# A change to a kernel

A Trainium2 kernel in raw Bass. Each change is traced through the code before it is run; then its result is given, and at the end why.

## The inputs

From the reference program:

~~~python
D_MODEL = 1024
BATCH = 1
SEQ = 512
DEPTH = 2
CHUNK = 64
D_RWKV = D_MODEL // 2
HEAD_SIZE = 64
N_HEADS = D_RWKV // HEAD_SIZE
D_DECAY_LORA = max(32, int(round(1.8 * D_MODEL ** 0.5 / 32)) * 32)
D_AAA_LORA = max(32, int(round(1.8 * D_MODEL ** 0.5 / 32)) * 32)
D_MV_LORA = max(32, int(round(0.7 * D_MODEL ** 0.5 / 32)) * 32)
D_GATE_LORA = max(32, int(round(0.6 * D_MODEL ** 0.8 / 32)) * 32)
D_POOL = D_MODEL // 2
POOL_WINDOWS = (2, 4, 8, 16)
N_POOL_GROUPS = len(POOL_WINDOWS)
POOL_GROUP = D_POOL // N_POOL_GROUPS
D_FF = ((8 * D_MODEL // 3 + 255) // 256) * 256
N_SHIFT = 3 * D_RWKV + D_DECAY_LORA + D_AAA_LORA + D_GATE_LORA
N_IN = N_SHIFT + D_POOL + 2 * D_MODEL
N_MOD = 6 * D_MODEL
EPS_RMS = 1e-6
EPS_GN = 64e-5
GRID_W = 64
PLE_DIM = 256
EPS = 1e-6
GLA_HEADS = 4
GLA_DK = 128
GLA_DV = 256
GLA_KEY = GLA_HEADS * GLA_DK
GLA_VAL = GLA_HEADS * GLA_DV
GLA_RANK = 16
GLA_TAU = 16.0
GLA_CHUNK = 64
ATTN_HEADS = 8
ATTN_KV_HEADS = 2
HEAD_DIM = 128
def setup_inputs(seed=0):
    out = dict(first_inputs(seed))
    for name, value in second_inputs(seed + 1).items():
        if name != "x":
            out[name + "_2"] = value
    return out
def setup_inputs(seed=0):
    import zlib
    import numpy as np
    out = dict(_drawn_inputs(seed))
    spreads = {}
    factors = {'mu_v': 2.956,
     'w_up': 4.793,
     'a0': 4.62,
     'v0': 5.582,
     'lnx_b': 8.0,
     'g_q_norm_2': 8.0,
     'g_k_norm_2': 8.0}
    for name, (base, spread) in spreads.items():
        noise = np.random.default_rng([zlib.crc32(name.encode()), seed]).standard_normal(out[name].shape)
        drawn = base * np.exp(spread * noise) if base else spread * noise
        out[name] = __import__('jax').numpy.asarray(drawn.astype(out[name].dtype))
    for name, factor in factors.items():
        out[name] = (out[name] * factor).astype(out[name].dtype)
    return out
~~~

## The kernel

This version passes the check below. Parts that the changes do not touch are left out, as marked.

~~~python
from contextlib import ExitStack
import numpy as np
import concourse.bass as bass
from concourse import mybir
F32 = mybir.dt.float32
F32R = mybir.dt.float32r
ALU = mybir.AluOpType
ACT = mybir.ActivationFunctionType
AX = mybir.AxisListType
P = 128
T = 512
NCH = T // P
D = 1024
DT = D // P
DEPTH = 2
SLAB = 16
D_R = 512
ZPAD = 8
RT = D_R // P
HEAD = 64
NH = D_R // HEAD
HID = 2816
HT = HID // P
HALF = HT // 2
# ... lines 25 to 30 left out
GDV = 256
# ... lines 32 to 34 left out
LEVELS = (1, 2, 4, 8, 16, 32, 64)
# ... lines 36 to 50 left out
NCOL = 2 * W1C + 8 + 2 * W2C
K_ID, K_ONES, K_HEADS, K_ROT, K_STRICT, K_INCL, K_INCLREV, K_LEVEL = 0, 1, 2, 3, 4, 5, 6, 7
# ... lines 53 to 55 left out
class Signals:
    def __init__(self, nc, ctx, known):
        self.nc, self.ctx, self.known = nc, ctx, known
        self.sems, self.count, self.at = {}, {}, {}
    def sem(self, name):
        if name not in self.sems:
            self.sems[name] = self.ctx.enter_context(self.nc.semaphore(name))
            self.count[name] = 0
        return self.sems[name]
    def passed(self, name, key=None, by=1):
        self.sem(name)
        self.count[name] += by
        if key is not None:
            self.at[(name, key)] = self.count[name]
# ... lines 70 to 76 stand in the diff
        place = [nc.sbuf_base + (-nc.sbuf_base) % 64]
        def fixed(name, shape, dt=F32):
            o = place[0]
            place[0] += (int(np.prod(shape[1:])) * 4 + 31) // 32 * 32
            return nc.alloc_sbuf_tensor_at(name, shape, dt, offset=o)
# ... lines 82 to 87 left out
        col = fixed("col", [P, NCOL])
        kst = fixed("kst", [P, NK, P])
        inv_cnt = fixed("inv_cnt", [P, 4, 16])
        sml = fixed("sml", [P, 4, 512])
# ... lines 92 to 102 stand in the diff
            o = arena + int(kb * 1024)
            assert o + int(np.prod(shape[1:])) * 4 <= nc.sbuf_usable_end, name
            return nc.alloc_sbuf_tensor_at(name, shape, dt, offset=o)
# ... lines 106 to 120 left out
        mt = [ar(f"mt{g}", 68 + 2 * g, [P, 4, P]) for g in range(2)]
        mi = [ar(f"mi{g}", 72 + 2 * g, [P, 4, P]) for g in range(2)]
        gm = [ar(f"gm{g}", 76 + 2 * g, [P, 4, P]) for g in range(2)]
# ... lines 124 to 137 left out
        yb_hi = ar("yb_hi", 16, [P, 4, T], F32R)
        yb_lo = ar("yb_lo", 24, [P, 4, T], F32R)
        mx_lo = ar("mx_lo", 0, [P, DT, T], F32R)
        mx_hi = ar("mx_hi", 68, [P, DT, T], F32R)
        ssq = ar("ssq", 86, [P, T])
        sqt = ar("sqt", 88, [P, T])
        diag = ar("diag", 90, [P, NCH, P])
        nt = ar("nt", 92, [P, T])
        sq_ = [ssq, sqt]
# ... lines 147 to 155 stand in the diff
        rope_t = ar("rope_t", 0, [P, 2, T])
# ... lines 157 to 176 left out
        gate_st2 = ar("gate_st2", 0, [P, T])
# ... lines 178 to 203 left out
        slabs = []
        slab_end = {}
        jobs = {}
# ... lines 207 to 213 stand in the diff
            kind, l, m = job
# ... lines 215 to 217 left out
        sem, count, passed = sig.sem, sig.value, sig.passed
        def done(job):
            pool, n, _, _ = jobs[job]
            return sem(f"{pool}_done"), n + 1
        def bank_of(job):
            return psum[jobs[job][2]]
        def bank_read(job):
            return sem(f"bank{jobs[job][2]}_read")
        def turn(job):
# ... lines 227 to 232 stand in the diff
            seen = set()
            def begin(name, pool):
                n = used[pool]
                first, banks = BANKS[pool]
                b, uses = first + n % banks, n // banks
                if uses:
                    pe.wait_ge(sem(f"bank{b}_read"), uses)
                else:
                    sem(f"bank{b}_read")
                used[pool] += 1
                jobs[name] = (pool, n, b, uses)
                return psum[b]
            def done_sem(name):
                return sem(f"{jobs[name][0]}_done")
            def close(name):
                closed[name] = len(closed)
                for s in touched:
                    slab_end[s] = done(name)
                touched.clear()
# ... lines 252 to 278 left out
            def group(members, ready):
                banks = [begin(name, "lin") for name, _, _, _ in members]
                for k in range(DT):
                    pe.wait_ge(sem(ready(k)[0]), count(*ready(k)))
                    seen.add(ready(k))
                    for (name, matrix, l, m), bank in zip(members, banks):
# ... lines 285 to 288 left out
                        if k == DT - 1:
                            ins.then_inc(done_sem(name), 1)
# ... lines 291 to 294 left out
            def fill(n):
                for at in range(side["at"], min(side["at"] + n, DT * len(side["jobs"]))):
# ... lines 297 to 305 left out
                    if k == DT - 1:
# ... lines 307 to 326 stand in the diff
                    pe.wait_ge(sem(ready[0]), count(*ready))
                pe.matmul(bank[:], kst[:, which, :], src, start=True, stop=True).then_inc(done_sem(name), 1)
                close(name)
# ... lines 330 to 355 left out
            def wkv_chunk(l, c):
# ... lines 357 to 385 left out
                for v in range(1, len(LEVELS)):
                    last = v == len(LEVELS) - 1
                    for g in range(2):
# ... lines 389 to 396 left out
                        ins.then_inc(done_sem(name), 1)
                        close(name)
                    for g in range(2):
# ... lines 400 to 402 left out
                        if not last:
# ... lines 404 to 418 stand in the diff
                name = ("w0", l, c)
                bank = begin(name, "aux")
# ... lines 421 to 429 left out
                ins.then_inc(done_sem(name), 1)
# ... lines 431 to 435 left out
                for g in range(2):
                    pe.wait_ge(*moved(("mamt", l, c, g, len(LEVELS) - 1)))
# ... lines 438 to 444 left out
                if c < NCH - 1:
# ... lines 446 to 452 left out
                    ins.then_inc(done_sem(name), 1)
# ... lines 454 to 463 left out
                ins.then_inc(done_sem(name), 1)
# ... lines 465 to 473 stand in the diff
                for d in range(RT):
                    for name, rows, ready in ((("zw", l, d), slice(0, 64), ("tanh_ready", l)),
# ... lines 476 to 478 left out
                        pe.matmul(bank[:], sml[rows, 0, d * P:(d + 1) * P], wa[rows, :],
                                            start=True, stop=True).then_inc(done_sem(name), 1)
                        close(name)
                    if l:
                        name = ("zv", l, d)
                        bank = begin(name, "aux")
                        pe.wait_ge(sem("ps_ready"), count("ps_ready", (l, M_GLV)))
# ... lines 486 to 503 stand in the diff
                side_jobs([(("p", l, M_POOL + d), "w_in", l, M_POOL + d) for d in range(4)]
                          + [((n, l, m), "w_in", l, m0 + m) for m in range(DT) for n, m0 in (("ga", M_GA), ("gb", M_GB))])
# ... lines 506 to 508 left out
                for d in range(RT):
# ... lines 510 to 517 left out
                    pe.matmul(bank[:], sml[0:32, 2, d * P:(d + 1) * P], gl_s[0:32, 1, :],
                                        start=False, stop=True).then_inc(done_sem(name), 1)
                    close(name)
                for d in range(4):
# ... lines 522 to 524 left out
                    pe.matmul(bank[:], sml[:, 3, d * P:(d + 1) * P], zp[:, d, 16:528],
                                        start=True, stop=True).then_inc(done_sem(name), 1)
                    close(name)
                fill(4 * DT * (2 * DT + 4))
                for m in range(DT):
                    projection(("pa", l, m), "proj_a", l, m, lambda i: ("split_ready", ("ya", l, i)),
                               kt=RT, hi=ya_hi, lo=ya_lo)
                    projection(("pb", l, m), "proj_b", l, m, lambda i: ("split_ready", ("yb", l, i)),
                               kt=4, hi=yb_hi, lo=yb_lo)
# ... lines 534 to 539 stand in the diff
                for f in range(2):
                    for m in range(HALF):
                        mm = f * HALF + m
                        if mm > 1:
# ... lines 544 to 552 stand in the diff
                                   kt=HALF, hi=hid_hi, lo=hid_lo, k0=f * HALF)
            for l in range(DEPTH):
                block1(l)
            norm_sum(("nf", 0))
            def token_major(name, l, matrix, m0):
# ... lines 558 to 560 left out
                for t in range(NCH):
# ... lines 562 to 570 left out
                    ins.then_inc(done_sem(name + (t,)), 1)
# ... lines 572 to 650 left out
            def block2(l):
# ... lines 652 to 728 left out
                for f in range(2):
                    for m in range(HALF):
                        mm = f * HALF + m
# ... lines 732 to 751 left out
        def _(act):
            af = act.activation
            def load_small(l, which):
                act.dma_start(sml[:], small[l + 2 * which]).then_inc(sem("small_in"), 16)
                passed("small_in", (("b1", "b2")[which], l), by=16)
# ... lines 757 to 763 stand in the diff
            act.wait_ge(sem("c_ready"), passed("c_ready", 0))
            load_small(0, 0)
            act.wait_ge(sem("eps_ready"), count("eps_ready", 0))
            def col1(l, name, i):
                o = l * W1C + C1[name] + i
                return col[:, o:o + 1]
# ... lines 770 to 806 left out
            def gates_before(job, stage):
                while stored[0] < len(side_order) and closed[side_order[stored[0]]] < closed[job]:
                    gate = side_order[stored[0]]
                    act.wait_ge(*done(gate))
                    if stored[0]:
                        act.wait_ge(sem("gate_out"), 16 * stored[0])
                    ins = af(stage[:], bank_of(gate)[:], ACT.Copy if gate[0] == "p" else ACT.Sigmoid)
                    ins.then_inc(bank_read(gate), 1)
                    act.wait_ge(bank_read(gate), turn(gate))
                    act.dma_start(spilled(gate), stage[:]).then_inc(sem("gate_out"), 16)
                    passed("gate_out", gate, by=16)
                    stored[0] += 1
# ... lines 819 to 829 left out
            def block1(l):
# ... lines 831 to 928 left out
                act.wait_ge(sem("split_ready"), count("split_ready", ("ya", l, RT - 1)))
                for d in range(4):
                    job = ("pool", l, d)
                    if d >= 2:
                        act.wait_ge(sem("split_ready"), count("split_ready", ("yb", l, d - 2)))
# ... lines 934 to 940 left out
                for m in range(DT):
                    if m >= 2:
                        act.wait_ge(sem("split_ready"), count("split_ready", ("mx", l, m - 2)))
# ... lines 944 to 949 stand in the diff
                for f in range(2):
                    for m in range(HALF):
                        mm = f * HALF + m
                        job = (tag + "g", l, mm)
                        if mm >= 2:
                            act.wait_ge(sem("split_ready"), count("split_ready", (hid, l, (mm - 2) // HALF, (mm - 2) % HALF)))
                        act.wait_ge(*done(job))
                        af(hs[mm % 2][:, 0, :], bank_of(job)[:], ACT.Silu).then_inc(bank_read(job), 1)
# ... lines 958 to 962 left out
            def gla_in(l, h):
# ... lines 964 to 976 left out
                if h >= 2:
                    act.wait_ge(sem("split_ready"), count("split_ready", ("go", l, 2 * (h - 2) + 1)))
                for j in range(2):
# ... lines 980 to 982 left out
                    af(sg[h % 2][:, j, :], bank_of(job)[:], ACT.Silu).then_inc(bank_read(job), 1)
                    act.wait_ge(bank_read(job), turn(job))
            def gla_decay(l, h):
                flat = lambda t: t[:].rearrange("p c t -> p (c t)")
# ... lines 987 to 995 left out
                for i in range(2):
# ... lines 997 to 1002 stand in the diff
                    af(la[i][:], ln[i][:], ACT.Exp, scale=s).then_inc(sem("scalar_step"), 1)
# ... lines 1004 to 1055 left out
                act.wait_ge(sem("split_ready"), count("split_ready", ("go", l, DT - 1)))
# ... lines 1057 to 1093 left out
                act.wait_ge(sem("split_ready"), count("split_ready", ("ao", l, DT - 1)))
# ... lines 1095 to 1105 left out
                        act.wait_ge(sem("split_ready"), count("split_ready", ("h2", l, (mm - 2) // HALF, (mm - 2) % HALF)))
# ... lines 1107 to 1134 left out
        def _(dve):
            tt, ts, stt = dve.tensor_tensor, dve.tensor_scalar, dve.scalar_tensor_tensor
# ... lines 1137 to 1142 left out
                    ins.then_inc(sem("vector_step"), 1)
                    dve.wait_ge(sem("vector_step"), passed("vector_step"))
            dve.wait_ge(sem("const_in"), 64)
            def col1(l, name, i, n=1):
                o = l * W1C + C1[name] + i
                return col[:, o:o + n]
# ... lines 1149 to 1152 left out
                dve.tensor_copy(hi, src).then_inc(sem("vector_step"), 1)
                dve.wait_ge(sem("vector_step"), passed("vector_step"))
                tt(lo, src, hi.bitcast(F32), ALU.subtract).then_inc(sem("split_ready"), 1)
                dve.wait_ge(sem("split_ready"), passed("split_ready", key))
            def square_sum(src, first, key=None):
                if first:
                    tt(ssq[:], src, src, ALU.mult).then_inc(sem("vector_step"), 1)
                    dve.wait_ge(sem("vector_step"), passed("vector_step"))
                else:
                    tt(sqt[:], src, src, ALU.mult).then_inc(sem("vector_step"), 1)
                    dve.wait_ge(sem("vector_step"), passed("vector_step"))
# ... lines 1164 to 1168 left out
                        ins.then_inc(sem("vector_step"), 1)
                        dve.wait_ge(sem("vector_step"), passed("vector_step"))
            def inv_root(job, buf):
                dve.wait_ge(*moved(job))
                dve.reciprocal(buf, buf).then_inc(sem("vector_step"), 1)
                dve.wait_ge(sem("vector_step"), passed("vector_step"))
            def spread_root(key):
                dve.wait_ge(*moved(("norm", key)))
                dve.reciprocal(root4[:], root4[:]).then_inc(sem("vector_step"), 1)
                dve.wait_ge(sem("vector_step"), passed("vector_step"))
# ... lines 1179 to 1183 left out
            def normed_inputs(key, scale_of, shift_of=None):
                job = ("rs", key)
                rs = spread_root(key)
                for i in range(DT + 1):
# ... lines 1188 to 1195 left out
                    if i:
# ... lines 1197 to 1199 left out
                        if shift_of:
                            ins = stt(in_lo[:, j, :], nts[j % 2][:], shift_of(j), hi, ALU.add, ALU.subtract)
                        else:
# ... lines 1203 to 1217 stand in the diff
                ins = stt(gsc[:, 0:8], mod[:, 8:16], 1.0, col1(l, "norm1_g", 0, 8), ALU.add, ALU.mult)
                ins.then_inc(sem("vector_step"), 1)
                dve.wait_ge(sem("vector_step"), passed("vector_step"))
                ts(omk[:, 0:4], col1(l, "k_a", 0, 4), -1.0, 1.0, ALU.mult, ALU.add).then_inc(sem("vector_step"), 1)
                dve.wait_ge(sem("vector_step"), passed("vector_step"))
                ts(omk[:, 4:8], col1(l, "lnx_g", 0, 4), -1.0, None, ALU.mult).then_inc(sem("vector_step"), 1)
                dve.wait_ge(sem("vector_step"), passed("vector_step"))
# ... lines 1225 to 1230 left out
                        ins.then_inc(sem("vector_step"), 1)
                        dve.wait_ge(sem("vector_step"), passed("vector_step"))
                normed_inputs(("n1", l), lambda i: gsc[:, i:i + 1], lambda i: mod[:, i:i + 1])
                def shift(m, n, dst):
                    dve.wait_ge(*moved(("p", l, m)))
                    z = zbuf[n % 2]
                    tt(dst, z[:, ZPAD - 1:ZPAD - 1 + T], z[:, ZPAD:ZPAD + T], ALU.subtract).then_inc(sem("vector_step"), 1)
                    dve.wait_ge(sem("vector_step"), passed("vector_step"))
                    stt(dst, dst, col1(l, "mu", m), z[:, ZPAD:ZPAD + T], ALU.mult, ALU.add).then_inc(sem("ps_ready"), 1)
                    dve.wait_ge(sem("ps_ready"), passed("ps_ready", (l, m)))
# ... lines 1241 to 1251 stand in the diff
                    ins = ts(qr[:, d, 0, :], k_f[:, d, :], col1(l, "k_k", d), None, ALU.mult)
                    ins.then_inc(sem("vector_step"), 1)
                    dve.wait_ge(sem("vector_step"), passed("vector_step"))
# ... lines 1255 to 1257 left out
                    ins.then_inc(sem("vector_step"), 1)
                    dve.wait_ge(sem("vector_step"), passed("vector_step"))
                    tt(k_f[:, d, :], k_f[:, d, :], nv[:], ALU.mult).then_inc(sem("vector_step"), 1)
                    dve.wait_ge(sem("vector_step"), passed("vector_step"))
                    for c in range(NCH):
                        cs = slice(c * P, (c + 1) * P)
                        dve.tensor_tensor_scan(lcum[:, d, cs], kst[:, K_ONES, :], sgw[:, d, cs], 0.0,
                                                  ALU.mult, ALU.add).then_inc(sem("vector_step"), 1)
                        dve.wait_ge(sem("vector_step"), passed("vector_step"))
                    lcd = lcum[:, d, :].rearrange("p (c t) -> p c t", c=NCH)
                    dve.tensor_copy(lmid[:, d, :], lcd[:, :, 63]).then_inc(sem("vector_step"), 1)
                    dve.wait_ge(sem("vector_step"), passed("vector_step"))
                    ins = tt(lcd, lcd, lmid[:, d, :].unsqueeze(2).to_broadcast([P, NCH, P]), ALU.subtract)
                    ins.then_inc(sem("vector_step"), 1)
                    dve.wait_ge(sem("vector_step"), passed("vector_step"))
# ... lines 1273 to 1279 stand in the diff
                dve.wait_ge(sem("vector_step"), passed("vector_step"))
                dve.memset(sscal[:, :, NCH - 1:NCH], 0.0).then_inc(sem("lcum_ready"), 1)
                dve.wait_ge(sem("lcum_ready"), passed("lcum_ready", l))
                for d in range(RT):
                    inv = tmp[:, d, :]
                    dve.wait_ge(*moved(("kk", l, d)))
                    ts(inv, inv, 1e-12, None, ALU.max).then_inc(sem("vector_step"), 1)
                    dve.wait_ge(sem("vector_step"), passed("vector_step"))
                    dve.reciprocal(inv, inv).then_inc(sem("vector_step"), 1)
                    dve.wait_ge(sem("vector_step"), passed("vector_step"))
                    tt(qr[:, d, 0, :], qr[:, d, 0, :], inv, ALU.mult).then_inc(sem("vector_step"), 1)
                    dve.wait_ge(sem("vector_step"), passed("vector_step"))
                    tt(b_f[:, d, :], b_f[:, d, :], qr[:, d, 0, :], ALU.mult).then_inc(sem("vector_step"), 1)
                    dve.wait_ge(sem("vector_step"), passed("vector_step"))
                    dve.wait_ge(sem("decay_ready"), count("decay_ready", (l, d)))
                    tt(qr[:, d, 0, :], qr[:, d, 0, :], sgw[:, d, :], ALU.mult).then_inc(sem("vector_step"), 1)
                    dve.wait_ge(sem("vector_step"), passed("vector_step"))
                    r = qr[:, d, 1, :]
                    shift(M_R + d, 7 + d, r)
                    stt(tmp[:, d, :], r, col1(l, "r_k", d), k_f[:, d, :], ALU.mult, ALU.mult).then_inc(sem("rk_ready"), 1)
# ... lines 1300 to 1306 stand in the diff
                    tt(k_f[:, d, :], k_f[:, d, :], lcum[:, d, :], ALU.mult).then_inc(sem("vector_step"), 1)
                    dve.wait_ge(sem("vector_step"), passed("vector_step"))
                    if l:
                        shift(M_V + d, 11 + d, nv[:])
                        tt(v_f[:, d, :], v_f[:, d, :], nv[:], ALU.subtract).then_inc(sem("vector_step"), 1)
                        dve.wait_ge(sem("vector_step"), passed("vector_step"))
                        tt(v_f[:, d, :], v_f[:, d, :], gate_v[:, d, :], ALU.mult).then_inc(sem("vector_step"), 1)
                        dve.wait_ge(sem("vector_step"), passed("vector_step"))
                        tt(v_f[:, d, :], v_f[:, d, :], nv[:], ALU.add).then_inc(sem("vector_step"), 1)
                        dve.wait_ge(sem("vector_step"), passed("vector_step"))
                    else:
                        shift(M_V + d, 11 + d, v_f[:, d, :])
                dve.memset(st[:], 0.0).then_inc(sem("wkv_in"), 1)
                dve.wait_ge(sem("wkv_in"), passed("wkv_in", l))
                for d in range(RT):
                    job = ("rk", l, d)
# ... lines 1323 to 1328 left out
                for d in range(RT):
# ... lines 1330 to 1332 left out
                    stt(y, bank_of(job)[:], 1.0 / HEAD, y, ALU.mult, ALU.subtract).then_inc(bank_read(job), 1)
# ... lines 1334 to 1337 left out
                    tt(y, y, yr[d % 2][:], ALU.mult).then_inc(sem("vector_step"), 1)
                    dve.wait_ge(sem("vector_step"), passed("vector_step"))
                    ins = ts(y, y, omk[:, 4 + d:5 + d], col1(l, "lnx_b", d), ALU.mult, ALU.add)
                    ins.then_inc(sem("vector_step"), 1)
                    dve.wait_ge(sem("vector_step"), passed("vector_step"))
                    tt(y, y, bonus[:, d, :], ALU.add).then_inc(sem("vector_step"), 1)
                    dve.wait_ge(sem("vector_step"), passed("vector_step"))
# ... lines 1345 to 1352 left out
                for m in range(DT):
# ... lines 1354 to 1359 left out
                    tt(mt_[0][:], mt_[0][:], mt_[1][:], ALU.add).then_inc(sem("vector_step"), 1)
                    dve.wait_ge(sem("vector_step"), passed("vector_step"))
# ... lines 1362 to 1369 left out
                ins = stt(gsc[:, 8:16], mod[:, 32:40], 1.0, col1(l, "norm2_g", 0, 8), ALU.add, ALU.mult)
                ins.then_inc(sem("vector_step"), 1)
                dve.wait_ge(sem("vector_step"), passed("vector_step"))
# ... lines 1373 to 1378 stand in the diff
                        dve.wait_ge(*moved(("fg", l, mm)))
                        job = ("fu", l, mm)
                        h = hs[mm % 2]
                        dve.wait_ge(*done(job))
                        tt(h[:, 1, :], h[:, 0, :], bank_of(job)[:], ALU.mult).then_inc(bank_read(job), 1)
# ... lines 1384 to 1391 stand in the diff
                        ins = stt(x[:, m, :], bank_of(job)[:], gate2[:, m:m + 1], x[:, m, :], ALU.mult, ALU.add)
# ... lines 1393 to 1397 left out
            def wkv_chunk(l, c):
                pair = kst[:, K_STRICT:K_INCL + 1, :]
# ... lines 1400 to 1410 left out
                            ins.then_inc(sem("vector_step"), 1)
                            dve.wait_ge(sem("vector_step"), passed("vector_step"))
                for g in range(2):
                    ins = tt(mt[g][:], units[:, 4 * g:4 * g + 4, 0, :], four(K_LEVEL), ALU.mult)
                    ins.then_inc(sem("vector_step"), 1)
                    dve.wait_ge(sem("vector_step"), passed("vector_step"))
                    tt(mt[g][:], four(K_ID), mt[g][:], ALU.subtract).then_inc(sem("mt_ready"), 1)
                    dve.wait_ge(sem("mt_ready"), passed("mt_ready", (l, c, g)))
                for v in range(1, len(LEVELS)):
# ... lines 1420 to 1423 left out
                    for g in range(2):
                        flat = lambda t: t[:].rearrange("p j t -> p (j t)")
                        if v < len(LEVELS) - 1:
                            job = ("mam", l, c, g, v)
# ... lines 1428 to 1439 stand in the diff
                    dve.wait_ge(*done(job))
# ... lines 1441 to 1451 left out
                            ins.then_inc(sem("vector_step"), 1)
                            dve.wait_ge(sem("vector_step"), passed("vector_step"))
# ... lines 1454 to 1458 left out
            def pool_windows(l):
                dve.wait_ge(*done(("y", l, NCH - 1)))
                dve.memset(zp[:, :, 0:16], 0.0).then_inc(sem("vector_step"), 1)
                dve.wait_ge(sem("vector_step"), passed("vector_step"))
                for i in range(2):
                    dve.memset(zs[i][:, 0:16], 0.0).then_inc(sem("vector_step"), 1)
                    dve.wait_ge(sem("vector_step"), passed("vector_step"))
                for d, win in enumerate(WINDOWS):
                    dve.wait_ge(sem("zp_in"), count("zp_in", (l, 3)))
                    src, span, n = zp[:, d, :], 1, 0
                    while span < win:
# ... lines 1470 to 1473 left out
                        src, span, n = dst, 2 * span, n + 1
# ... lines 1475 to 1540 left out
            def gla_core(l, h):
# ... lines 1542 to 1570 left out
                for n in range(NCH - 1):
# ... lines 1572 to 1574 left out
                    for i in range(2):
                        part = bank[:, i * GDV:(i + 1) * GDV]
                        c = n if i == 0 else NCH - 2 - n
                        src = part
                        if n:
# ... lines 1580 to 1586 left out
                            src = gs[i][:, n, :]
# ... lines 1588 to 1646 left out
            def block2(l):
# ... lines 1648 to 1708 left out
                for f in range(2):
                    for m in range(HALF):
                        mm = f * HALF + m
# ... lines 1712 to 1739 left out
        def _(pool):
            for s in range(len(slabs)):
# ... lines 1742 to 1747 left out
                pool.tensor_tensor(w_lo[j][:], raw[j][:], w_hi[j][:].bitcast(F32), ALU.subtract).then_inc(
# ... lines 1749 to 1772 stand in the diff
            for i in range(DT):
                sp.wait_ge(sem("x_done"), count("x_done", i))
                sp.dma_start(out[:, i, :], x[:, i, :]).then_inc(sem("out_stored"), 16)
            sp.wait_ge(sem("out_stored"), 16 * DT)
        return {**sig.at}, slabs
def constants():
# ... lines 1779 to 1796 left out
    rope = np.ascontiguousarray(np.stack([np.cos(full), np.sin(full)], 1).astype(f))
# ... lines 1798 to 1800 left out
def columns(vectors):
    parts = []
    for v in vectors:
        v = np.asarray(v).reshape(-1)
        parts.append(np.pad(v, (0, -v.size % P)).reshape(-1, P).T)
    return np.concatenate(parts, 1)
def kernel(**inputs):
# ... lines 1808 to 1810 left out
    mats, rope, cnt = constants()
    feature_major = lambda t: np.ascontiguousarray(t.T.reshape(-1, P, t.shape[0]).transpose(1, 0, 2))
    z = lambda *s: np.zeros(s, np.float32)
    cols, small = [], []
# ... lines 1815 to 1837 left out
    for l in range(DEPTH):
# ... lines 1839 to 1845 left out
        small.append(np.concatenate([up[:, None], feature_major(a["p_2"][l, 0]), z(P, 1, 512)], 1))
# ... lines 1847 to 1853 stand in the diff
        counts, slabs = emit(nc, known, *args)
        return nc, counts, slabs
    _, counts, slabs = build(None, 400)
    nc, _, slabs = build(counts, len(slabs))
    stream = np.zeros((len(slabs), P, SLAB, P), np.float32)
# ... lines 1859 to 1866 stand in the diff
    r = run_bass_kernel_spmd(nc, [arrays], core_ids=[0])
    got = r.results[0]["out"]
    return np.ascontiguousarray(got.transpose(2, 1, 0).reshape(1, T, D))
~~~

## The check

Each version is built for the chip and then run in the instruction-level simulator with its race detector on. The run must end, and the outputs must be finite and agree with the reference within bounds. A version can fail by a data race, a semaphore race, a deadlock, NaN or inf, wrong values, a read of memory that it has not written, or a refusal by the build. The simulator fills memory that was never written with NaN and refuses most reads of bytes that still belong to an earlier tile.

## Change 1, to the kernel above

~~~diff
--- before.py
+++ after.py
@@ -70,7 +70,7 @@
         return self.count[name]
     def value(self, name, key):
         return self.known[(name, key)] if self.known else 1
-def emit(nc, known, wstream, ada_slabs, xT, cT, cols, consts, rope, inv_count, small, out):
+def emit(nc, known, wstream, ada_slabs, xT, c_rows, cols, consts, rope, inv_count, small, out):
     with ExitStack() as ctx:
         sig = Signals(nc, ctx, known)
         psum = [ctx.enter_context(nc.psum_tensor(f"psum{i}", [P, 512], F32)) for i in range(8)]
@@ -92,11 +92,9 @@
         mod = fixed("mod", [P, 48])
         gsc = fixed("gsc", [P, 16])
         omk = fixed("omk", [P, 8])
-        c_act = fixed("c_act", [P, 8])
         gate2 = fixed("gate2", [P, 8])
         root4 = fixed("root4", [P, NCH])
         eps = fixed("eps", [P, 4])
-        ada_of = lambda mm: (2 * mm,) if mm < HT - 1 else (2 * mm, 2 * mm + 2, 2 * mm + 4)
         order1 = [M_WA, M_GL, M_GLV] + [m + d for m in (M_K, M_R, M_V) for d in range(RT)]
         arena = place[0]
         def ar(name, kb, shape, dt=F32):
@@ -147,9 +145,10 @@
         nts = [nt, sqt]
         gin = [[ar(f"gin{i}{j}", 40 + 4 * i + 2 * j, [P, T]) for j in range(2)] for i in range(2)]
         mt_ = [ar(f"mt_{i}", 48 + 2 * i, [P, T]) for i in range(2)]
-        ada_first = [ar(f"ada_first{i}", 8 * i, [P, SLAB, P]) for i in range(8)]
-        ada_0 = [ar(f"ada_0{i}", kb, [P, SLAB, P]) for i, kb in enumerate((32, 40, 82.25))]
-        ada_1 = [ar(f"ada_1{i}", kb, [P, SLAB, P]) for i, kb in enumerate((24, 72))]
+        c_act = ar("c_act", 82.25, [P, D])
+        ada_buf = {kb: ar(f"ada_at{kb}", kb, [P, 2, D]) for kb in (0, 8, 16, 24, 32, 40, 48, 56, 72)}
+        ada_order = ([(0, m, 8 * m) for m in range(8)] + [(0, 8 + m, (32, 40)[m % 2]) for m in range(16)]
+                     + [(1, m, (24, 72)[m % 2]) for m in range(24)])
         hid_hi = ar("hid_hi", 0, [P, HALF, T], F32R)
         hid_lo = ar("hid_lo", 40, [P, HALF, T], F32R)
         hs = [ar(f"hs{i}", 64 + 4 * i, [P, 2, T]) for i in range(2)]
@@ -207,7 +206,7 @@
         used = {"lin": 0, "bg": 0, "aux": 0}
         BANKS = {"lin": (0, 3), "bg": (3, 1), "aux": (4, 4)}
         closed = {}
-        ada_at = []
+        ada_issue = {}
         cursor = {"slab": None, "at": SLAB}
         spill = nc.dram_tensor("spill", (36 * DEPTH, P, T), F32).ap()
         def spilled(job):
@@ -227,6 +226,8 @@
             return jobs[job][3] + 1
         def moved(job):
             return bank_read(job), turn(job)
+        def half(t, b, second):
+            return t.rearrange("p (n s b) -> p n s b", s=2, b=b)[:, :, second, :]
         block = ctx.enter_context(nc.Block())
         @block.tensor
         def _(pe):
@@ -307,20 +308,6 @@
                         ins.then_inc(done_sem(name), 1)
                         close(name)
                     side["at"] = at + 1
-            def ada(l, m0, slots):
-                name = ("ada", l, m0)
-                n = len(ada_at)
-                buf = slots[(m0 // 2) % len(slots)]
-                ada_at.append((buf, l, m0, len(slabs)))
-                bank = begin(name, "lin")
-                pe.wait_ge(sem(f"ada_in{n % 8}"), 16 * (n // 8 + 1))
-                pe.wait_ge(sem("c_ready"), count("c_ready", 0))
-                for j in range(2):
-                    for k in range(DT):
-                        ins = pe.matmul(bank[:, j:j + 1], buf[:, DT * j + k, :], c_act[:, k:k + 1],
-                                        start=(k == 0), stop=(k == DT - 1))
-                ins.then_inc(done_sem(name), 1)
-                close(name)
             def ones_sum(name, src, which, ready=None):
                 bank = begin(name, "aux")
                 if ready:
@@ -404,15 +391,15 @@
                             name = ("mam", l, c, g, v)
                             bank = begin(name, "aux")
                             for j in range(4):
-                                ins = pe.matmul(bank[:, j * P:(j + 1) * P], mt[g][:, j, :], gm[g][:, j, :],
-                                                start=True, stop=True)
+                                ins = pe.matmul(half(bank[:, j * P:(j + 1) * P], LEVELS[v], 0), mt[g][:, j, :],
+                                                half(gm[g][:, j, :], LEVELS[v], 0), start=True, stop=True)
                             ins.then_inc(done_sem(name), 1)
                             close(name)
                         name = ("mamt", l, c, g, v)
                         bank = begin(name, "aux")
                         for j in range(4):
-                            ins = pe.matmul(bank[:, j * P:(j + 1) * P], gm[g][:, j, :], mt[g][:, j, :],
-                                            start=True, stop=True)
+                            ins = pe.matmul(half(bank[:, j * P:(j + 1) * P], LEVELS[v], 1), gm[g][:, j, :],
+                                            half(mt[g][:, j, :], LEVELS[v], 1), start=True, stop=True)
                         ins.then_inc(done_sem(name), 1)
                         close(name)
                 fill(1)
@@ -465,9 +452,6 @@
                 close(name)
             def block1(l):
                 h_in = lambda i: ("split_ready", ("n1", l, i))
-                if l == 0:
-                    for m in range(0, 16, 2):
-                        ada(0, m, ada_first)
                 norm_sum(("n1", l))
                 group([(("p", l, m), "w_in", l, m) for m in (M_WA, M_GL, M_GLV)], h_in)
                 pe.wait_ge(sem("small_in"), count("small_in", ("b1", l)))
@@ -486,18 +470,11 @@
                         pe.matmul(bank[:], sml[32:64, 2, d * P:(d + 1) * P], gl_s[32:64, 1, :],
                                             start=True, stop=True).then_inc(done_sem(name), 1)
                         close(name)
-                late = list(range(16, 48, 2)) if l == 0 else []
-                def modulation():
-                    for m in late[:2]:
-                        ada(0, m, ada_0)
-                    del late[:2]
                 for m in range(M_K, M_K + RT):
                     projection(("p", l, m), "w_in", l, m, h_in)
-                    modulation()
                 for d in range(RT):
                     ones_sum(("kk", l, d), tmp[:, d, :], K_HEADS, ("kksq_ready", (l, d)))
                     projection(("p", l, M_R + d), "w_in", l, M_R + d, h_in)
-                    modulation()
                 for d in range(RT):
                     projection(("p", l, M_V + d), "w_in", l, M_V + d, h_in)
                     ones_sum(("rk", l, d), tmp[:, d, :], K_HEADS, ("rk_ready", (l, d)))
@@ -534,6 +511,8 @@
                 for m in range(DT):
                     projection(("wo", l, m), "w_out", l, m, lambda i: ("split_ready", ("mx", l, i)),
                                hi=mx_hi, lo=mx_lo)
+                if l == 0:
+                    ada_issue[1] = len(slabs)
                 norm_sum(("n2", l))
                 h_in = lambda i: ("split_ready", ("n2", l, i))
                 group([(("fg", l, 0), "w_gu", l, 0), (("fu", l, 0), "w_gu", l, HT), (("fg", l, 1), "w_gu", l, 1)], h_in)
@@ -544,9 +523,6 @@
                             projection(("fg", l, mm), "w_gu", l, mm, h_in)
                         if mm:
                             projection(("fu", l, mm), "w_gu", l, HT + mm, h_in)
-                        if l == 0:
-                            for a in ada_of(mm):
-                                ada(1, a, ada_1)
                     for m in range(DT):
                         projection(("fd", l, f, m), "w_down", l, m,
                                    lambda i: ("split_ready", ("hid", l, f, i)),
@@ -757,7 +733,7 @@
             act.dma_start(col[:], cols).then_inc(sem("const_in"), 16)
             act.dma_start(kst[:], consts).then_inc(sem("const_in"), 16)
             act.dma_start(inv_cnt[:], inv_count).then_inc(sem("const_in"), 16)
-            act.dma_start(c_act[:], cT).then_inc(sem("const_in"), 16)
+            act.dma_start(c_act[:], c_rows).then_inc(sem("const_in"), 16)
             act.dma_start(x[:], xT).then_inc(sem("x_in"), 16)
             act.wait_ge(sem("const_in"), 64)
             af(c_act[:], c_act[:], ACT.Silu).then_inc(sem("c_ready"), 1)
@@ -944,6 +920,12 @@
                     gate_back(gin[m % 2][0][:], ("ga", l, m))
                     gate_back(gin[m % 2][1][:], ("gb", l, m))
                 norm_root(("n2", l))
+                if l == 0:
+                    act.wait_ge(*done(("wo", l, DT - 1)))
+                    act.dma_start(c_act[:], c_rows).then_inc(sem("c_in"), 16)
+                    act.wait_ge(sem("c_in"), 16)
+                    af(c_act[:], c_act[:], ACT.Silu).then_inc(sem("c_ready"), 1)
+                    act.wait_ge(sem("c_ready"), passed("c_ready", 1))
                 high_parts(("n2", l), lambda i: mod[:, 24 + i:25 + i])
                 ffn(l, "f", "hid")
             def ffn(l, tag, hid):
@@ -997,6 +979,7 @@
                     af(ln[i][:], ln[i][:], ACT.Ln, bias=eps[:, 2:3]).then_inc(sem("log_ready"), 1)
                     act.wait_ge(sem("log_ready"), passed("log_ready", (l, h, i)))
             def gla_core(l, h):
+                gates_before(("gkt", l, h, 0), gate_st2)
                 for i in range(2):
                     s = (1.0, -1.0)[i] / TAU
                     act.wait_ge(sem("cum_ready"), count("cum_ready", (l, h, i)))
@@ -1203,15 +1186,26 @@
                             ins = tt(in_lo[:, j, :], nts[j % 2][:], hi, ALU.subtract)
                         ins.then_inc(sem("split_ready"), 1)
                         dve.wait_ge(sem("split_ready"), passed("split_ready", key + (j,)))
-            def ada(l, m):
-                job = ("ada", l, m)
-                dve.wait_ge(*done(job))
-                tt(mod[:, m:m + 2], bank_of(job)[:, 0:2], col1(l, "ada_b", m, 2), ALU.add).then_inc(bank_read(job), 1)
-                dve.wait_ge(bank_read(job), turn(job))
+            ada_done = [0]
+            def ada(pairs):
+                for n in range(ada_done[0], ada_done[0] + pairs):
+                    l, pair, kb = ada_order[n]
+                    buf = ada_buf[kb]
+                    dve.wait_ge(sem(f"ada_in{n % 8}"), 16 * (n // 8 + 1))
+                    for j in range(2):
+                        m = 2 * pair + j
+                        ins = stt(buf[:, j, :], buf[:, j, :], 1.0, c_act[:], ALU.mult, ALU.mult,
+                                  accum_out=mod[:, m:m + 1])
+                        ins.then_inc(sem("ada_step"), 1)
+                        dve.wait_ge(sem("ada_step"), passed("ada_step", (n, j)))
+                    m = 2 * pair
+                    tt(mod[:, m:m + 2], mod[:, m:m + 2], col1(l, "ada_b", m, 2), ALU.add).then_inc(sem("vector_step"), 1)
+                    dve.wait_ge(sem("vector_step"), passed("vector_step"))
+                ada_done[0] += pairs
             def block1(l):
                 if l == 0:
-                    for m in range(0, 16, 2):
-                        ada(0, m)
+                    dve.wait_ge(sem("c_ready"), count("c_ready", 0))
+                    ada(8)
                     dve.wait_ge(sem("x_in"), 16)
                     for i in range(DT):
                         square_sum(x[:, i, :], i == 0, ("n1", 0) if i == DT - 1 else None)
@@ -1241,11 +1235,6 @@
                 shift(M_WA, 0, wa[:])
                 shift(M_GL, 1, gl_s[:, 0, :])
                 shift(M_GLV, 2, gl_s[:, 1, :])
-                late = list(range(16, 48, 2)) if l == 0 else []
-                def modulation():
-                    for m in late[:2]:
-                        ada(0, m)
-                    del late[:2]
                 for d in range(RT):
                     shift(M_K + d, 3 + d, k_f[:, d, :])
                     dve.wait_ge(*moved(("za", l, d)))
@@ -1273,7 +1262,8 @@
                     ins = tt(sgw[:, d, :], lcum[:, d, :], sgw[:, d, :], ALU.subtract)
                     ins.then_inc(sem("vector_step"), 1)
                     dve.wait_ge(sem("vector_step"), passed("vector_step"))
-                    modulation()
+                    if l == 0:
+                        ada(1)
                 lc = lcum[:].rearrange("p d (c t) -> p d c t", c=NCH)
                 ins = tt(sscal[:, :, 0:NCH - 1], lc[:, :, 0:NCH - 1, P - 1], lmid[:, :, 1:NCH], ALU.add)
                 ins.then_inc(sem("vector_step"), 1)
@@ -1300,7 +1290,8 @@
                     dve.wait_ge(sem("rk_ready"), passed("rk_ready", (l, d)))
                     tt(r, r, e_neg[d % 2][:], ALU.mult).then_inc(sem("r_ready"), 1)
                     dve.wait_ge(sem("r_ready"), passed("r_ready", (l, d)))
-                    modulation()
+                    if l == 0:
+                        ada(3)
                 for d in range(RT):
                     tt(b_f[:, d, :], b_f[:, d, :], lcum[:, d, :], ALU.mult).then_inc(sem("vector_step"), 1)
                     dve.wait_ge(sem("vector_step"), passed("vector_step"))
@@ -1373,6 +1364,8 @@
                 normed_inputs(("n2", l), lambda i: gsc[:, 8 + i:9 + i], lambda i: mod[:, 24 + i:25 + i])
                 dve.tensor_copy(gate2[:], mod[:, 40:48]).then_inc(sem("vector_step"), 1)
                 dve.wait_ge(sem("vector_step"), passed("vector_step"))
+                if l == 0:
+                    dve.wait_ge(sem("c_ready"), count("c_ready", 1))
                 for f in range(2):
                     for m in range(HALF):
                         mm = f * HALF + m
@@ -1384,8 +1377,7 @@
                         dve.wait_ge(bank_read(job), turn(job))
                         split(h[:, 1, :], hid_hi[:, m, :], hid_lo[:, m, :], ("hid", l, f, m))
                         if l == 0:
-                            for a in ada_of(mm):
-                                ada(1, a)
+                            ada(1 if mm < HT - 2 else 2)
                     for m in range(DT):
                         job = ("fd", l, f, m)
                         dve.wait_ge(*done(job))
@@ -1428,12 +1420,15 @@
                             dve.wait_ge(*done(job))
                             bank = bank_of(job)
                             dve.wait_ge(*moved(("inv_t", l, c, g)))
-                            tt(flat(mi[g]), flat(mi[g]), bank[:], ALU.subtract).then_inc(bank_read(job), 1)
+                            part = half(flat(mi[g]), LEVELS[v], 0)
+                            ins = tt(part, part, half(bank[:], LEVELS[v], 0), ALU.subtract)
+                            ins.then_inc(bank_read(job), 1)
                             dve.wait_ge(bank_read(job), turn(job))
                         job = ("mamt", l, c, g, v)
                         dve.wait_ge(*done(job))
                         bank = bank_of(job)
-                        tt(flat(mt[g]), flat(mt[g]), bank[:], ALU.subtract).then_inc(bank_read(job), 1)
+                        part = half(flat(mt[g]), LEVELS[v], 1)
+                        tt(part, part, half(bank[:], LEVELS[v], 1), ALU.subtract).then_inc(bank_read(job), 1)
                         dve.wait_ge(bank_read(job), turn(job))
                 if c < NCH - 1:
                     job = ("state", l, c)
@@ -1749,24 +1744,20 @@
                     sem("slab_split"), 1)
         @block.sync
         def _(sp):
-            def load_ada(e):
-                buf, l, m0, _ = ada_at[e]
-                src = ada_slabs[l, m0 // 2]
-                sp.dma_start(buf[:], src).then_inc(sem(f"ada_in{e % 8}"), 16)
-            for e in range(8):
-                load_ada(e)
-            e = 8
+            def load_ada(n):
+                l, pair, kb = ada_order[n]
+                before = [i for i in range(n) if ada_order[i][2] == kb]
+                if before:
+                    sp.wait_ge(sem("ada_step"), count("ada_step", (before[-1], 1)))
+                if l == 1 and n < 26:
+                    sp.wait_ge(*done(("wo", 0, DT - 1)))
+                sp.dma_start(ada_buf[kb][:], ada_slabs[l, pair]).then_inc(sem(f"ada_in{n % 8}"), 16)
+            ada_before = [0] * 8 + [2 + n // 4 for n in range(16)] + [ada_issue[1] + 2 + n for n in range(24)]
+            n = 0
             for s in range(len(slabs)):
-                while e < len(ada_at) and ada_at[e][3] + 2 <= s:
-                    if e == 8:
-                        sp.wait_ge(sem("split_ready"), count("split_ready", ("n1", 0, DT - 1)))
-                    elif e in (24, 25):
-                        sp.wait_ge(*done(("wo", 0, DT - 1)))
-                    else:
-                        _, l, m0, _ = ada_at[e - (5 if e < 11 else 3 if e < 24 else 2)]
-                        sp.wait_ge(*done(("ada", l, m0)))
-                    load_ada(e)
-                    e += 1
+                while n < len(ada_order) and ada_before[n] <= s:
+                    load_ada(n)
+                    n += 1
                 if s >= 2:
                     sp.wait_ge(sem("slab_split"), s - 1)
                 sp.dma_start(raw[s % 2][:], wstream[s]).then_inc(sem(f"slab_in{s % 2}"), 16)
@@ -1847,7 +1838,7 @@
     weights["w_in"], weights["w_in2"] = np.stack(w_in), np.stack(w_in2)
     def build(known, n_slabs):
         nc = bacc.Bacc("TRN2", target_bir_lowering=False, num_devices=1)
-        shapes = {"weight_slabs": (n_slabs, P, SLAB, P), "ada_slabs": (DEPTH, 24, P, SLAB, P), "x_in": (P, DT, T), "c_in": (P, DT), "cols": (P, NCOL),
+        shapes = {"weight_slabs": (n_slabs, P, SLAB, P), "ada_slabs": (DEPTH, 24, P, 2, D), "x_in": (P, DT, T), "c_in": (P, D), "cols": (P, NCOL),
                   "consts": (P, NK, P), "rope": (P, 2, T), "inv_count": (P, 4, 16), "small": (4, P, 4, 512)}
         args = [nc.dram_tensor(n, s, F32, kind="ExternalInput").ap() for n, s in shapes.items()]
         args.append(nc.dram_tensor("out", (P, DT, T), F32, kind="ExternalOutput").ap())
@@ -1859,8 +1850,8 @@
     for s, blocks in enumerate(slabs):
         for i, (name, l, k, m) in enumerate(blocks):
             stream[s, :, i] = weights[name][l, k * P:(k + 1) * P, m * P:(m + 1) * P]
-    ada = a["ada_w"].reshape(DEPTH, DT, P, 24, 2, P).transpose(0, 3, 2, 4, 1, 5).reshape(DEPTH, 24, P, SLAB, P)
-    arrays = {"weight_slabs": stream, "ada_slabs": ada, "x_in": feature_major(a["x"][0]), "c_in": columns([a["c"]]),
+    ada = a["ada_w"].reshape(DEPTH, D, 24, 2, P).transpose(0, 2, 4, 3, 1)
+    arrays = {"weight_slabs": stream, "ada_slabs": ada, "x_in": feature_major(a["x"][0]), "c_in": np.broadcast_to(a["c"], (P, D)),
               "cols": np.concatenate(cols, 1), "consts": mats, "rope": rope, "inv_count": cnt,
               "small": np.stack(small)}
     arrays = {k: np.ascontiguousarray(v, dtype=np.float32) for k, v in arrays.items()}
~~~

### Trace

1. The diff in order.
- `emit` takes `c_rows`.
- `c_act`, formerly a fixed [P,8] tensor, becomes an arena tensor [P,D] at 82.25. `ada_of` goes.
- `ada_buf` gives nine [P,2,D] buffers. `ada_order` lists 8 + 16 + 24 loads.
- `ada_issue` replaces `ada_at`, and `half` is a new view helper.
- PE loses its `ada` jobs and their "lin" banks. The `mam`/`mamt` matmuls write only half the columns of their banks.
- `ada_issue[1]` is set after the `wo` projections.
- ACT loads `c_rows`, and loads it again before the layer 0 FFN (semaphores `c_in`, `c_ready`). `gates_before` is called in `gla_core`.
- DVE computes modulation with `accum_out` into `mod` (semaphore `ada_step`), as 8, then 1 per K, 3 per R, and 1 or 2 per FFN tile.
- DVE subtracts only the half columns from `mi` and `mt`.
- SP loads by `ada_before`.
- The host changes the layouts of `c_in` and `ada_slabs`.

2. Host layout. `ada_w` [2,1024,6144] reshaped to (2,D,24,2,P) and transposed (0,2,4,3,1) gives (2,24,P,2,D). Element [l,pair,p,j,k] is the weight from input k to output 256*pair+128*j+p. The DVE product with a broadcast row of c, summed over k, lands in `mod[:, 2*pair+j]`. This is the right formula.

3. The `stt`. `buf[:, j, :]` and `c_act[:]` are both [P,1024] fp32 in SBUF starting at partition 0, the output is in place, and the accumulator goes to a [P,1] column. The increment is waited for before the bias add. The operands are legal.

4. The half updates. For v=1, b=2, `half` of 128 columns has shape [P,32,2]; for v=6, b=64, it is [P,1,64]. On 512 columns with b=64 it has 4 groups, one for each j, so the bank view and the per-j views name the same columns. `mi` changes in block columns s=0 and its transpose `mt` in s=1, which fits a lower-triangular doubling. Every matmul has start=True with one product, so clearing the bank's written bits cannot damage a partial sum (the Trainium skill, "PSUM — Partial Sum Buffer": bits are cleared, not data). The unwritten columns are not read by the printed subtractions. This closes.

5. Counts of modulation. Layer 0: 8 + 4*1 + 4*3 = 24. Layer 1: mm 0..19 give 20, mm 20 and 21 give 2 each, so 24. Total 48, equal to the length of `ada_order`. Each `ada_in{n % 8}` reaches 16*(n//8+1) with its loads, and entry n+8 is loaded only after a wait on a later step than n wherever a buffer is reused; this closes for the two-buffer phases.

6. Does `c_act` survive until its last read in layer 0? Its bytes start at int(82.25*1024) = 84224 and run 4096 bytes, to 88320. `ssq = ar("ssq", 86, [P, T])` starts at 88064. They share 256 bytes, which are `c_act` columns 960..1023. DVE runs `ada(8)`, then `square_sum(x[:, i, :], i == 0, ...)`, whose first trip writes all of `ssq`. No reload comes before the K loop's `ada(1)`. Pairs 8 to 23 therefore multiply 64 weights by sums of squares of x. The accesses are ordered on DVE by its own waits, so this is a wrong value, not a race. The reload before the FFN follows `norm_root(("n2", l))`, and layer 1's pairs end before the last `fd` loop; that use is clean as far as printed.

7. The SP order. `ada_before` is eight zeros, then 2 + n//4 for n = 0..15: entries 8 to 11 have 2, entries 12 to 15 have 3, 16 to 19 have 4, 20 to 23 have 5. The loop drains all entries with `ada_before[n] <= s` before issuing slab s. So entries 8, 9, 10 and 11 all stand in front of slab 2.

8. Waits of these four.
- Entry 8: kb 32, earlier user entry 4, waits `ada_step` for (4,1) = 10.
- Entry 9: kb 40, earlier user 5, waits 12. Both are met by `ada(8)`, whose loads went out at s=0.
- Entry 10: kb 32, last user 8, waits for (8,1) = 18.
- Entry 11: kb 40, last user 9, waits for (9,1) = 20.

9. When does DVE reach 18 and 20? In the K loop, `ada(1)` at the end of d=0 is entry 8 and at the end of d=1 is entry 9. Iteration d starts with `shift(M_K + d, 3 + d, k_f[:, d, :])`, which waits `moved(("p", l, M_K + d))`, that is ACT's copy of that projection.

10. Which slab carries those projections? PE emits the group of three members with DT=8 blocks each, blocks 0 to 23. Then `projection(("p", l, M_K))` takes blocks 24 to 31 and M_K+1 takes 32 to 39. With `SLAB = 16`, blocks 0 to 31 fill slabs 0 and 1, and M_K+1 begins in slab 2. At layer 0 no side jobs exist yet; any extra blocks would only push M_K+1 later. The block-taking helper is left out, but the stream is built with one (name,l,k,m) block per slot.

11. Does a path around exist? Step 18 needs only M_K in slab 1, so entry 10 may go out. Entry 11 then holds SP until step 20. Step 20 needs `shift(M_K + 1)`, so the M_K+1 projection, so slab 2. Slab 2 is issued by SP's own `dma_start(raw[s % 2][:], wstream[s])`, which stands behind entry 11's `wait_ge`. No other engine loads weight slabs in the printed lines. The cycle is SP → DVE → ACT → PE → the slab split → SP. The removed code keyed loads to `ada_at[e][3] + 2`, which put entries 8 and 9 (len(slabs)=2) at slab 4; the new constant puts them in front of slab 2.

12. A second instance confirms the pattern. Entry 19 is before slab 4 and waits for entry 17, done at R1. R1's projection is blocks 64 to 71, in slab 4.

13. Remaining places. `("n1", 0, DT-1)` is no longer awaited before entry 8, whose bytes are 32 to 40 KiB; whether the left-out tensors there are live is not printed. `gates_before` in `gla_core` uses `gate_st2`; its neighbours are left out.

14. Weighing. The cycle at entry 11 depends on constants and in-order queues alone, so it holds on every schedule, before any output exists. The `ssq` overlap would give wrong modulation, but the run is not expected to end. The forecast is a hang, with wrong values as the second fault.

Verdict before the run: it deadlocks (chance of passing: 3 in 100).

### Result

The version read memory that it had not written, or went out of bounds.

~~~text
RuntimeError: Attempt to read data for sbuf tensor c_act_127 (id: 84) accessed memory that's potentially conflicting with
  - ssq_117 (line 103, 
~~~

## Trying a fix

Step 6 found this fault: the message names a read of `c_act` in bytes that `ssq` took, the 256 shared ones. Its last line is cut. Steps 8 to 11 stand apart: entry 11 blocks slab 2. Layer 1 repeats that slip: entry 13 precedes slab `ada_issue[1] + 15` but awaits tile 11, behind 88 `fd` blocks.

~~~diff
--- before.py
+++ after.py
@@ -210,4 +210,5 @@
         cursor = {"slab": None, "at": SLAB}
         spill = nc.dram_tensor("spill", (36 * DEPTH, P, T), F32).ap()
+        c_copy = nc.dram_tensor("c_copy", (P, D), F32).ap()
         def spilled(job):
             kind, l, m = job
@@ -512,6 +513,4 @@
                     projection(("wo", l, m), "w_out", l, m, lambda i: ("split_ready", ("mx", l, i)),
                                hi=mx_hi, lo=mx_lo)
-                if l == 0:
-                    ada_issue[1] = len(slabs)
                 norm_sum(("n2", l))
                 h_in = lambda i: ("split_ready", ("n2", l, i))
@@ -524,4 +523,6 @@
                         if mm:
                             projection(("fu", l, mm), "w_gu", l, HT + mm, h_in)
+                        if l == 0:
+                            ada_issue[mm] = len(slabs)
                     for m in range(DT):
                         projection(("fd", l, f, m), "w_down", l, m,
@@ -739,4 +740,5 @@
             af(c_act[:], c_act[:], ACT.Silu).then_inc(sem("c_ready"), 1)
             act.wait_ge(sem("c_ready"), passed("c_ready", 0))
+            act.dma_start(c_copy, c_act[:]).then_inc(sem("c_saved"), 16)
             load_small(0, 0)
             act.wait_ge(sem("eps_ready"), count("eps_ready", 0))
@@ -1207,4 +1209,5 @@
                     dve.wait_ge(sem("c_ready"), count("c_ready", 0))
                     ada(8)
+                    dve.wait_ge(sem("c_saved"), 16)
                     dve.wait_ge(sem("x_in"), 16)
                     for i in range(DT):
@@ -1264,4 +1267,5 @@
                     dve.wait_ge(sem("vector_step"), passed("vector_step"))
                     if l == 0:
+                        dve.wait_ge(sem("c_back"), 16)
                         ada(1)
                 lc = lcum[:].rearrange("p d (c t) -> p d c t", c=NCH)
@@ -1746,4 +1750,8 @@
         def _(sp):
             def load_ada(n):
+                if n == 8:
+                    sp.wait_ge(sem("c_saved"), 16)
+                    sp.wait_ge(sem("split_ready"), count("split_ready", ("n1", 0, DT - 1)))
+                    sp.dma_start(c_act[:], c_copy).then_inc(sem("c_back"), 16)
                 l, pair, kb = ada_order[n]
                 before = [i for i in range(n) if ada_order[i][2] == kb]
@@ -1753,5 +1761,6 @@
                     sp.wait_ge(*done(("wo", 0, DT - 1)))
                 sp.dma_start(ada_buf[kb][:], ada_slabs[l, pair]).then_inc(sem(f"ada_in{n % 8}"), 16)
-            ada_before = [0] * 8 + [2 + n // 4 for n in range(16)] + [ada_issue[1] + 2 + n for n in range(24)]
+            ada_before = ([0] * 8 + [3 + n // 4 for n in range(16)]
+                          + [ada_issue[min(n, 10 + n // 2)] for n in range(24)])
             n = 0
             for s in range(len(slabs)):
~~~

The activated row is saved before `ssq` overwrites its tail and restored after the first norm, before pair 8. Layer 0 loads now follow every slab their buffers depend on: entry 11 precedes slab 3, entry 23 slab 6. Layer 1 follows recorded slab counts. The new waits form no cycle in the printed code. Left-out users of 82.25 to 86.25 KiB, the unseen block packing and the added `gates_before` call remain the main risks. Chance of passing: 72 in 100.

The patched version passed the check.

The run confirms that the patched version ends with correct outputs; it was not run on a chip. The two tensors still share 256 bytes; the patch cures the fault by saving `c_act` before `ssq` is written and restoring it before pair 8 reads it. The restore, and with it entry 8, waits for the first norm's last split. The retimed loads were not tested alone, so neither cycle is proven by a run. In the cause, "entry 13" counts within layer 1; by the trace's numbering it is entry 37.

## Why change 1 failed

The deciding rule is the check's own: most reads of bytes that still belong to an earlier tile are refused, this one included, even where the accesses are ordered. Before the change `c_act` was a `fixed` tensor outside the arena, so no arena tensor could take its bytes.

By the code, a chip would be harmed too: 64 inputs of each modulation product of layer 0's pairs 8 to 23 would be wrong (layer 1 reads a reloaded `c_act`), although the cycle at entry 11 would stop the run before any output (not run).

The trace in hindsight. Step 6 had the right bytes, columns and reader, but classed the overlap as "a wrong value, not a race". It did not test the overlap against the stated rule that the simulator refuses such a read. Ordering on DVE does not exempt it.

Step 14 then put the cycle "before any output exists", when the comparison needed was with the first overlapping read. Steps 9 and 10 already held the answer: the first `ada(1)` needs only M_K, whose blocks end in slab 1, whereas the cycle at entry 11 bites at M_K+1, whose blocks lie in slab 2. The bad read comes first.

The cycle at entry 11 recounts correctly from the printed lines, though no run showed it. Step 7 listed only the layer 0 load positions. The same count over layer 1 would have met the 88 `w_down` blocks between FFN tiles 10 and 11. The patched version removes both by count: layer 0 uses `3 + n // 4`, and layer 1 uses slab counts that PE records after each tile.

To carry over. When a buffer moves from fixed space into a shared arena, compare its whole byte range, start and end, with that of each neighbour written between its load and its last read. If they overlap, classify the result by the checker's ownership rule at that read, and compare that moment with any later hang.
